# A change to a kernel

A Trainium2 kernel in raw Bass. Each change is traced through the code before it is run; then its result is given, and at the end why.

## The inputs

From the reference program:

~~~python
D_MODEL = 1024
BATCH = 1
SEQ = 1024
DEPTH = 2
CHUNK = 64
BRANCH_WIDTH = D_MODEL // 2
N_BRANCHES = 4
HEAD_DIM = 64
N_Q_HEADS = BRANCH_WIDTH // HEAD_DIM
N_KV_HEADS = 2
Q_PER_KV = N_Q_HEADS // N_KV_HEADS
KV_WIDTH = N_KV_HEADS * HEAD_DIM
WINDOW = 128
WINDOW_CHUNKS = WINDOW // CHUNK
ROPE_THETA = 10000.0
POOL_WINDOWS = (2, 4, 8, 16)
N_POOL_GROUPS = len(POOL_WINDOWS)
POOL_GROUP = BRANCH_WIDTH // N_POOL_GROUPS
SGU_CHUNK = 128
N_SGU_GROUPS = 4
SGU_GROUP = BRANCH_WIDTH // N_SGU_GROUPS
CONV_WIDTH = 31
EPS = 1e-6
_SIZES = (
    BRANCH_WIDTH, KV_WIDTH, KV_WIDTH, BRANCH_WIDTH,
    BRANCH_WIDTH, BRANCH_WIDTH,
    BRANCH_WIDTH, BRANCH_WIDTH, BRANCH_WIDTH,
    BRANCH_WIDTH, BRANCH_WIDTH, BRANCH_WIDTH,
    N_BRANCHES * D_MODEL,
)
IN_WIDTH = int(sum(_SIZES))
SPLIT_POINTS = tuple(int(v) for v in np.cumsum(_SIZES)[:-1])
kernel_name = "hybrid_parallel_gated_streaming_block"
_drawn_inputs = setup_inputs
def setup_inputs(seed: int = 0) -> dict:
    key = jax.random.key(seed)
    ks = jax.random.split(key, 20)
    f32 = jnp.float32
    nrm = lambda k, shape, s: jax.random.normal(k, shape, f32) * s
    L, W = DEPTH, BRANCH_WIDTH
    return {
        "x": nrm(ks[0], (BATCH, SEQ, D_MODEL), 1.0),
        "norm_g": 1.0 + nrm(ks[1], (L, D_MODEL), 0.05),
        "w_in": nrm(ks[2], (L, D_MODEL, IN_WIDTH), D_MODEL ** -0.5),
        "q_norm_g": 1.0 + nrm(ks[3], (L, HEAD_DIM), 0.05),
        "k_norm_g": 1.0 + nrm(ks[4], (L, HEAD_DIM), 0.05),
        "attn_sinks": nrm(ks[5], (L, N_Q_HEADS), 0.5),
        "pool_mix": nrm(ks[6], (L, N_POOL_GROUPS, POOL_GROUP, POOL_GROUP), POOL_GROUP ** -0.5),
        "pool_scale": 1.0 + nrm(ks[7], (L, W), 0.1),
        "sgu_ln_g": 1.0 + nrm(ks[8], (L, W), 0.05),
        "sgu_ln_b": nrm(ks[9], (L, W), 0.02),
        "sgu_w": nrm(ks[10], (L, N_SGU_GROUPS, SGU_CHUNK, SGU_CHUNK), SGU_CHUNK ** -0.5),
        "sgu_b": 1.0 + nrm(ks[11], (L, N_SGU_GROUPS, SGU_CHUNK), 0.1),
        "conv_w": nrm(ks[12], (L, CONV_WIDTH, W), CONV_WIDTH ** -0.5),
        "conv_b": nrm(ks[13], (L, W), 0.02),
        "conv_ln_g": 1.0 + nrm(ks[14], (L, W), 0.05),
        "conv_ln_b": nrm(ks[15], (L, W), 0.02),
        "w_branch": nrm(ks[16], (L, N_BRANCHES, W, D_MODEL), W ** -0.5),
        "w_out": nrm(ks[17], (L, D_MODEL, D_MODEL), D_MODEL ** -0.5),
    }
def setup_inputs(seed=0):
    import zlib
    import numpy as np
    out = dict(_drawn_inputs(seed))
    spreads = {}
    factors = {'q_norm_g': 8.0,
     'k_norm_g': 8.0,
     'attn_sinks': 8.0,
     'sgu_ln_g': 3.358,
     'sgu_ln_b': 7.84,
     'conv_b': 5.627,
     'conv_ln_g': 3.896,
     'conv_ln_b': 8.0}
    for name, (base, spread) in spreads.items():
        noise = np.random.default_rng([zlib.crc32(name.encode()), seed]).standard_normal(out[name].shape)
        drawn = base * np.exp(spread * noise) if base else spread * noise
        out[name] = __import__('jax').numpy.asarray(drawn.astype(out[name].dtype))
    for name, factor in factors.items():
        out[name] = (out[name] * factor).astype(out[name].dtype)
    return out
~~~

## The kernel

This version passes the check below. Parts that the changes do not touch are left out, as marked.

~~~python
from contextlib import ExitStack
import concourse.bass as bass
from concourse import mybir
from concourse.alu_op_type import AluOpType as ALU
F32 = mybir.dt.float32
F32R = mybir.dt.float32r
ACT = mybir.ActivationFunctionType
AX = mybir.AxisListType
ds = bass.ds
P = 128
LAYERS = 2
D = 1024
SEQ = 1024
W = 512
HD = 64
CHUNK = 64
NCHUNK = SEQ // CHUNK
KT = D // P
WT = W // P
TT = SEQ // P
HALF = 512
NQT = 4
NPAIRS = TT * 2
TAPS = 31
PADC = TAPS + 1
POOL_W = (2, 4, 8, 16)
POOL_PAD = 16
H_TILES = [(), (0, 1), (2, 3), (4, 5), (6, 7), (), (), ()]
EPS = 1e-6
SCALE = HD ** -0.5
NEG = -1e30
S_GLU, S_VS, S_U, S_QKV, S_ZC, S_MC, S_ZA, S_MA, S_P, S_ZB, S_MB, S_ZD, S_MD, S_OUT, STEPS = (
    0, 8, 12, 16, 22, 26, 42, 46, 62, 66, 70, 86, 90, 106, 122)
PAIR = STEPS // 2
def unit_bases():
    at, out = 0, {}
    for s in range(STEPS + 1):
        out[s] = at
        merge = any(a <= s < a + 16 for a in (S_MC, S_MA, S_MB, S_MD))
        at += 1 if merge and (s - S_MC) % 2 else 2
    return out
UB = unit_bases()
UNITS = UB[STEPS]
UK = 4
UW = UK * P
SLOTS = 4
RAWS = 2
C_G = 0
C_CW = C_G + KT
C_CB = C_CW + WT * TAPS
C_CLG = C_CB + WT
C_CLB = C_CLG + WT
C_PS = C_CLB + WT
C_SINK = C_PS + WT
C_N = C_SINK + 8
MAXS, NMAX, SDIFF, PSUM_, ESINK, DEN, RDEN = range(7)
R_G, R_B, R_BS, R_QK, R_N = 0, W, 2 * W, 3 * W, 3 * W + 2 * HD
def hybrid_block(nc, x, wstream, cols, rows, sgu_wt, pool_mix, rope, ident_in, mask_in, edge_in, out):
    ctx = ExitStack()
    with ctx:
        cursor = [(nc.sbuf_base + 63) // 64 * 64]
        def place(name, shape, dt, at=None):
            n = 4
            for v in shape[1:]:
                n *= v
            if at is None:
                at = cursor[0]
                cursor[0] = at + (n + 63) // 64 * 64
                assert cursor[0] <= nc.sbuf_usable_end, (name, cursor[0], nc.sbuf_usable_end)
            return nc.alloc_sbuf_tensor_at(name, shape, dt, offset=at)
        def sem(name):
            return ctx.enter_context(nc.semaphore(name))
        hhi = place("hhi", [P, KT, SEQ], F32R)
        hlo = place("hlo", [P, KT, SEQ], F32R)
        at_x = cursor[0]
        xm = place("xm", [P, KT, SEQ], F32)
        cosb = place("cosb", [P, TT, HD // 2], F32, at_x)
        sinb = place("sinb", [P, TT, HD // 2], F32, at_x + 1024)
# ... lines 79 to 82 left out
        rt1 = place("rt1", [P, W], F32, at_x + 26624)
        rt2 = place("rt2", [P, W], F32, at_x + 28672)
        at_b = cursor[0]
        bhi = place("bhi", [P, WT, SEQ], F32R)
        blo = place("blo", [P, WT, SEQ], F32R)
        rowb = place("rowb", [P, R_N], F32, at_b)
        sgt = place("sgt", [P, WT, P], F32, at_b + 7168)
        stmp = place("stmp", [P, SEQ], F32, at_b + 9216)
        diag = place("diag", [P, TT // 2, P], F32, at_b + 13312)
        htmp = place("htmp", [P, 2, HALF], F32, at_b + 15360)
        pmix = place("pmix", [P, WT, P], F32, at_b)
        edge = place("edge", [P, WT, POOL_PAD], F32, at_b + 2048)
        pool1 = place("pool1", [P, POOL_PAD + SEQ], F32, at_b + 2560)
        pool2 = place("pool2", [P, POOL_PAD + SEQ], F32, at_b + 2560 + 4160)
        pooled = place("pooled", [P, 2, SEQ], F32, at_b + 2560 + 8320)
        raw = place("raw", [P, RAWS, UW], F32)
        whi = place("whi", [P, SLOTS, UW], F32R)
        wlo = place("wlo", [P, SLOTS, UW], F32R)
        at_conv = cursor[0]
# ... lines 102 to 113 left out
        EV = [ev[:, p, POOL_PAD:POOL_PAD + SEQ] for p in range(2)]
        at_sums = cursor[0]
        sumsq = place("sumsq", [P, SEQ], F32)
        qs = place("qs", [P, 2, NQT, CHUNK], F32, at_sums)
        ks = place("ks", [P, 2, P], F32, at_sums + 2048)
# ... lines 119 to 124 left out
        mv = place("mv", [P, TT, 2], F32)
        allp = place("allp", [P, LAYERS + 1, C_N], F32)
        par = place("par", [P, C_N], F32)
        rms = place("rms", [P, TT // 2], F32)
        nsink = place("nsink", [P, 8], F32)
        epst = place("epst", [P, 1], F32)
        ones = place("ones", [P, P], F32)
        ident = place("ident", [P, P], F32)
        mask = place("mask", [P, 2, CHUNK], F32)
        acc = ctx.enter_context(nc.psum_tensor("acc", [P, 2, SEQ], F32))
        aux = ctx.enter_context(nc.psum_tensor("aux", [P, 2, SEQ], F32))
        const_loaded = sem("const_loaded")
        x_loaded = [sem(f"x_loaded{i}") for i in range(4)]
        x_copied = sem("x_copied")
        rows_loaded = sem("rows_loaded")
        mix_loaded = sem("mix_loaded")
        xin_loaded = sem("xin_loaded")
        x_stored = sem("x_stored")
        raw_loaded = [sem(f"raw_loaded{i}") for i in range(RAWS)]
        hi_split = sem("hi_split")
        unit_split = sem("unit_split")
        unit_used = sem("unit_used")
        acc_read = [sem(f"acc_read{p}") for p in range(2)]
        consts_made = sem("consts_made")
        par_ready = sem("par_ready")
        tok_summed = sem("tok_summed")
# ... lines 151 to 192 left out
        mix_hi = sem("mix_hi")
        mix_ready = sem("mix_ready")
        xsq_ready = sem("xsq_ready")
        xsq_added = sem("xsq_added")
        rope_loaded = sem("rope_loaded")
        settled = sem("settled")
        block = ctx.enter_context(nc.Block())
        def used(L, s, k=0):
            return L * UNITS + (UB[s] + k)
        def settle(eng):
            eng.sem_inc(settled, 1)
        def wait_read(eng, L, s, more=0):
            eng.wait_ge(acc_read[s % 2], L * PAIR + more + (s // 2 + 2))
        @block.sync
        def _(sp):
            for t, src in ((allp, cols), (ident, ident_in), (mask, mask_in)):
                sp.dma_start(t[:], src).then_inc(const_loaded, 16)
            sp.dma_start(raw[:, 0, :], wstream[0]).then_inc(raw_loaded[0], 16)
            for q in range(4):
                t, k0 = q // 2, (q % 2) * UK
                for k in range(k0, k0 + UK):
                    sp.dma_start(xm[:, k, t * HALF:(t + 1) * HALF],
                                 x[k * P:(k + 1) * P, t * HALF:(t + 1) * HALF]).then_inc(x_loaded[q], 16)
            sp.dma_start(raw[:, 1, :], wstream[1]).then_inc(raw_loaded[1], 16)
            with sp.Fori(1, LAYERS * UNITS // RAWS) as b:
                for i in range(RAWS):
                    sp.wait_ge(unit_split, b * RAWS + (i - RAWS + 1))
                    sp.dma_start(raw[:, i, :], wstream[b * RAWS + i]).then_inc(raw_loaded[i], 16)
        @block.gpsimd
        def _(pool):
            def split(i, loads, n, first):
                pool.wait_ge(raw_loaded[i % RAWS], loads * 16)
                if not first:
                    pool.wait_ge(unit_used, n - (SLOTS - 1))
                    settle(pool)
                nc.gpsimd.tensor_scalar(whi[:, i, :], raw[:, i % RAWS, :], 1.0, 0.0, ALU.mult,
                                        ALU.add).then_inc(hi_split, 1)
                pool.wait_ge(hi_split, n + 1)
                nc.gpsimd.tensor_tensor(wlo[:, i, :], raw[:, i % RAWS, :],
                                        whi[:, i, :].bitcast(F32), ALU.subtract).then_inc(unit_split, 1)
            for i in range(SLOTS):
                split(i, i // RAWS + 1, i, True)
            with pool.Fori(1, LAYERS * UNITS // SLOTS) as b:
                for i in range(SLOTS):
                    split(i, b * (SLOTS // RAWS) + (i // RAWS + 1), b * SLOTS + i, False)
        @block.tensor
        def _(pe):
            def unit(L, u, slot, kbase, p, src, first, last, halves=(0, 1), done=1):
                hi, lo = src
                pe.wait_ge(unit_split, L * UNITS + u + 1)
                for k in range(UK):
                    wh = whi[:, slot, k * P:(k + 1) * P]
                    wl = wlo[:, slot, k * P:(k + 1) * P]
                    for n, (w, m) in enumerate(((wh, hi), (wh, lo), (wl, hi))):
                        for t in halves:
                            mm = nc.tensor.matmul(
                                acc[:, p, t * HALF:(t + 1) * HALF], w,
                                m[:, kbase + k, t * HALF:(t + 1) * HALF],
                                start=first and k == 0 and n == 0,
                                stop=last and k == UK - 1 and n == 2)
                if done:
                    mm.then_inc(unit_used, done)
            H = (hhi, hlo)
            B = (bhi, blo)
            def project(L, s, between=None, su=0, sr=0, halves=(0, 1), mixed=None):
                p = s % 2
                pe.wait_ge(acc_read[p], L * PAIR + sr + (s // 2 + 1))
                if mixed is not None:
                    pe.wait_ge(mix_ready, L * 2 * KT + (mixed * KT + UK))
                unit(L, UB[s] + su, UB[s] % SLOTS, 0, p, H, True, False, halves)
                if between:
                    between()
                if mixed is not None:
                    pe.wait_ge(mix_ready, L * 2 * KT + (mixed * KT + KT))
                unit(L, UB[s] + 1 + su, (UB[s] + 1) % SLOTS, UK, p, H, False, True, halves)
            def projects(L, s0, n, halves=(0, 1), mixed=None):
                with pe.Fori(0, n // 2) as it:
                    for i in range(2):
                        project(L, s0 + i, None, it * 4, it, halves, mixed)
            def first_tiles(L):
                for n in range(4):
                    p, k = n // 2, n % 2
                    if k == 0:
                        pe.wait_ge(acc_read[p], L * PAIR + 1)
                    pe.wait_ge(h_ready, L * 2 * KT + (k + 1) * UK)
                    unit(L, n, n, k * UK, p, H, k == 0, k == 1, (0,), 0)
                    if n < 2:
                        (token_sums, spread)[n](L * 2 + 1, 1)
                for n, count in ((0, 1), (2, 0), (1, 2), (3, 1)):
                    p, k = n // 2, n % 2
                    pe.wait_ge(h_ready, L * 2 * KT + (KT + (k + 1) * UK))
                    unit(L, n, n, k * UK, p, H, k == 0, k == 1, (1,), count)
            def token_sums(stage, t):
                pe.wait_ge(xsq_added, stage * KT + KT)
                for n in range(TT // 2):
                    mm = nc.tensor.matmul(aux[:, 0, n:n + 1], sumsq[:, t * HALF + n * P:t * HALF + (n + 1) * P],
                                          ones[:, 0:1], start=True, stop=True)
                mm.then_inc(tok_summed, 1)
            def spread(stage, t):
                pe.wait_ge(rms_diag, stage + 1)
                nc.tensor.matmul(aux[:, 1, t * HALF:(t + 1) * HALF], ones[:],
                                 diag[:].rearrange("p n c -> p (n c)"),
                                 start=True, stop=True).then_inc(rms_spread, 1)
            def merge(L, s0, nb, attention=None):
                with pe.Fori(0, 2) as it:
                    for i in range(4):
# ... lines 299 to 309 left out
            def turn(L, n, prev):
                p = n % 2
                prev()
                for t in range(TT):
                    mm = nc.tensor.transpose(aux[:, p, t * P:(t + 1) * P],
                                             EV[p][:, t * P:(t + 1) * P], ident[:])
                mm.then_inc(turned, 1)
            def turn_v(L, j):
                def prev():
                    wait_read(pe, L, S_VS + j)
                    if j >= 2:
                        pe.wait_ge(turn_read, L * 10 + (j - 1))
                turn(L, j, prev)
            def turn_qkv(L, j):
                def prev():
                    wait_read(pe, L, S_QKV + j)
                    if j >= 2:
                        pe.wait_ge(rot_read, L * 5 + (j - 1))
                    else:
                        pe.wait_ge(sgu_read, L * 4 + 4)
                turn(L, 4 + j, prev)
            def turn_rot(L, j):
                pe.wait_ge(roped, L * 5 + (j + 1))
                for t in range(TT):
                    mm = nc.tensor.transpose(aux[:, j % 2, t * P:(t + 1) * P],
                                             rot[:, j % 2, t * P:(t + 1) * P], ident[:])
                mm.then_inc(rot_turned, 1)
            def attention(L):
                def stage(which, it, i):
                    n0 = L * KT + it * 4 + i
                    if which == 0:
# ... lines 341 to 369 left out
            def ones_sum(src, p, done):
                for t in range(2):
                    mm = nc.tensor.matmul(aux[:, p, t * HALF:(t + 1) * HALF], ones[:],
                                          src[:, t * HALF:(t + 1) * HALF], start=True, stop=True)
                mm.then_inc(done, 1)
            def pool_mix_tile(L, j):
                pe.wait_ge(pooled_ready, L * WT + (j + 1))
                if j >= 2:
                    pe.wait_ge(ob_ready, L * WT + (j - 1))
                for t in range(2):
                    mm = nc.tensor.matmul(aux[:, j % 2, t * HALF:(t + 1) * HALF], pmix[:, j, :],
                                          pooled[:, j % 2, t * HALF:(t + 1) * HALF],
                                          start=True, stop=True)
                mm.then_inc(pool_mixed, 1)
            pe.wait_ge(const_loaded, 48)
            pe.wait_ge(consts_made, 1)
            def sgu_mix(L, groups):
                if groups[0] == 0:
                    pe.wait_ge(vs_ready, L + 1)
                    pe.wait_ge(turn_read, L * 10 + 4)
                for g in groups:
                    if g >= 2:
                        pe.wait_ge(sgu_read, L * 4 + (g - 1))
                    for n in range(TT):
                        mm = nc.tensor.matmul(aux[:, g % 2, n * P:(n + 1) * P],
                                              vs[:, n, g * P:(g + 1) * P], sgt[:, g, :],
                                              start=True, stop=True)
                    mm.then_inc(sgu_mixed, 1)
            token_sums(0, 0)
            spread(0, 0)
            with pe.Fori(0, LAYERS) as L:
# ... lines 401 to 432 left out
                def conv_mean():
                    pe.wait_ge(conv_summed, L + 1)
                    pe.wait_ge(ob_ready, L * 4 + 4)
                    ones_sum(sumsq, 0, d_mean)
                project(L, S_ZD, conv_mean)
                project(L, S_ZD + 1)
                pe.wait_ge(d_sumsq, L + 1)
                ones_sum(sumsq, 1, d_var)
                project(L, S_ZD + 2)
                project(L, S_ZD + 3)
                merge(L, S_MD, 4)
                projects(L, S_OUT, KT, (0,), 0)
                project(L, S_OUT + KT, lambda: token_sums(L * 2 + 2, 0), halves=(1,), mixed=1)
                project(L, S_OUT + KT + 1, lambda: spread(L * 2 + 2, 0), halves=(1,), mixed=1)
                projects(L, S_OUT + KT + 2, KT - 2, (1,), 1)
        out_v = out.rearrange("(k p) t -> p k t", p=P)
        @block.scalar
        def _(act):
            def evac(L, s, dst, func, su=0):
                act.wait_ge(unit_used, L * UNITS + UB[s + 1] + su)
                nc.scalar.activation(dst, acc[:, s % 2, :], func).then_inc(acc_read[s % 2], 1)
            def take_z(L, zi, s0, i, it=0):
                act.wait_ge(z_taken, L * 12 + it * 2 + (zi * 4 + i + 1))
                evac(L, s0 + i, EV[(s0 + i) % 2], ACT.Silu, it * 4)
            def gates(L, s0, n_taken):
                if n_taken:
                    act.wait_ge(z_taken, L * 12 + n_taken + 2)
                with act.Fori(0, KT) as d:
                    act.wait_ge(acc_read[1], L * PAIR + d + (s0 // 2 + 1))
                    act.wait_ge(unit_used, L * UNITS + d * 3 + (UB[s0] + 2))
                    nc.scalar.activation(EV[0], acc[:, 0, :], ACT.Sigmoid).then_inc(acc_read[0], 1)
            def rms_stage(stage):
                act.wait_ge(tok_summed, stage + 1)
                nc.scalar.activation(rms[:], aux[:, 0, 0:TT // 2], ACT.Sqrt, bias=epst[:],
                                     scale=1.0 / D).then_inc(rms_root, 1)
            def h_rounded(stage, t, k, it=0):
                act.wait_ge(h_scaled, stage * KT + it + (k + 1))
                settle(act)
                nc.scalar.activation(hhi[:, ds(it + k, 1), t * HALF:(t + 1) * HALF], htmp[:, k % 2, :],
                                     ACT.Copy).then_inc(h_hi, 1)
            act.sem_inc(acc_read[0], 1)
            act.sem_inc(acc_read[1], 1)
            act.sem_inc(z_taken, 2)
            act.sem_inc(o_ready, 1)
            act.wait_ge(const_loaded, 48)
            act.wait_ge(consts_made, 1)
            for n in range(2 * KT):
                t, k = n // KT, n % KT
                if k % UK == 0:
                    act.wait_ge(x_loaded[n // UK], 16 * UK)
                if n >= 2:
                    act.wait_ge(xsq_added, n - 1)
                nc.scalar.activation(EV[n % 2][:, 0:HALF], xm[:, k, t * HALF:(t + 1) * HALF],
                                     ACT.Square).then_inc(xsq_ready, 1)
                if n == KT + 1:
                    rms_stage(0)
                if n >= KT + 2 and n % 2:
                    h_rounded(0, 0, n - KT - 3)
                    h_rounded(0, 0, n - KT - 2)
            h_rounded(0, 0, KT - 2)
            h_rounded(0, 0, KT - 1)
            act.dma_start(out, x).then_inc(x_copied, 16)
            with act.Fori(0, LAYERS) as L:
                nc.scalar.activation(par[:], allp[:].rearrange("p l n -> p (l n)")[:, ds(L * C_N, C_N)],
                                     ACT.Copy).then_inc(par_ready, 1)
                rms_stage(L * 2 + 1)
                with act.Fori(0, KT // 2) as it:
                    for i in range(2):
                        h_rounded(L * 2 + 1, 1, i, it * 2)
                act.dma_start(rowb[:], rows[ds(L, 1), :].partition_broadcast(P)).then_inc(rows_loaded, 16)
                act.dma_start(sgt[:], sgu_wt[ds(L, 1)]).then_inc(rows_loaded, 16)
                act.wait_ge(h_ready, L * 2 * KT + 2 * KT)
                act.dma_start(cosb[:], rope[0]).then_inc(rope_loaded, 16)
                act.dma_start(sinb[:], rope[1]).then_inc(rope_loaded, 16)
                with act.Fori(0, WT) as j:
                    act.wait_ge(acc_read[1], L * PAIR + j + 1)
                    act.wait_ge(unit_used, L * UNITS + j * 4 + 2)
                    nc.scalar.activation(EV[0], acc[:, 0, :], ACT.Sigmoid).then_inc(acc_read[0], 1)
                act.wait_ge(acc_read[1], L * PAIR + (S_VS // 2 + 1))
                for j in range(4):
                    if j >= 2:
                        act.wait_ge(turned, L * 10 + (j - 1))
                    evac(L, S_VS + j, EV[j % 2], ACT.Copy)
                for j in range(4):
                    evac(L, S_U + j, oc[:, j, :], ACT.Copy)
# ... lines 518 to 521 left out
                def take_turned(j):
                    act.wait_ge(turned, L * 10 + (j + 5))
                    if j == 5:
                        nc.scalar.activation(vt[:], aux[:, 1, :], ACT.Copy).then_inc(turn_read, 1)
                        return
                    if j:
                        act.wait_ge(roped, L * 5 + j)
                    nc.scalar.activation(tok[:], aux[:, j % 2, :], ACT.Copy)
                    nc.scalar.activation(sqt[:], aux[:, j % 2, :], ACT.Square).then_inc(turn_read, 1)
                    act.wait_ge(qk_meansq, L * 5 + (j + 1))
                    nc.scalar.activation(stq[:, 1, :], stq[:, 0, :], ACT.Sqrt, bias=epst[:],
                                         scale=1.0 / HD).then_inc(qk_root, 1)
                def take_rotated(j):
                    act.wait_ge(rot_turned, L * 5 + (j + 1))
                    dst = kt[:] if j == NQT else qo[:, j, :]
                    nc.scalar.activation(dst, aux[:, j % 2, :], ACT.Copy).then_inc(rot_read, 1)
# ... lines 538 to 547 left out
                def stage_qk(m, prev):
                    for e in range(2):
                        nc.scalar.activation(qs[:, e, :, :],
                                             qo[:, :, ds(m * P + e * CHUNK, CHUNK)], ACT.Copy)
                    nc.scalar.activation(ks[:, 0, 0:CHUNK], kt[:, ds(m * P, CHUNK)], ACT.Copy)
                    nc.scalar.activation(ks[:, 0, CHUNK:P], kt[:, ds(prev * CHUNK, CHUNK)], ACT.Copy)
                    nc.scalar.activation(ks[:, 1, :], kt[:, ds(m * P, P)], ACT.Copy).then_inc(staged, 1)
# ... lines 555 to 561 left out
                with act.Fori(0, 2) as it:
                    for i in range(4):
# ... lines 564 to 579 left out
                        act.wait_ge(acc_read[1], L * PAIR + it * 4 + (s // 2 + 1))
                        act.wait_ge(unit_used, L * UNITS + it * 12 + (UB[s] + 2))
                        nc.scalar.activation(EV[0], acc[:, 0, :], ACT.Sigmoid).then_inc(acc_read[0], 1)
                wait_read(act, L, S_ZA - 1)
                with act.Fori(0, 2) as it:
                    for i in range(2):
                        take_z(L, 1, S_ZA, i, it)
                gates(L, S_MA, 8)
                act.wait_ge(unit_used, used(L, S_P))
                act.dma_start(pmix[:], pool_mix[ds(L, 1)]).then_inc(mix_loaded, 16)
                act.dma_start(edge[:], edge_in).then_inc(mix_loaded, 16)
                wait_read(act, L, S_P - 1)
                def take_mixed(j):
                    act.wait_ge(pool_mixed, L * WT + (j + 1))
                    nc.scalar.activation(oc[:, j, :], aux[:, j % 2, :], ACT.Copy,
                                         scale=par[:, C_PS + j:C_PS + j + 1]).then_inc(ob_ready, 1)
# ... lines 596 to 619 left out
                for j in range(WT):
                    act.wait_ge(d_normed, L * WT + (j + 1))
                    nc.scalar.activation(csq[:, j, :], conv[:, j, PADC:PADC + SEQ], ACT.Silu,
                                         bias=par[:, C_CLB + j:C_CLB + j + 1],
                                         scale=par[:, C_CLG + j:C_CLG + j + 1]).then_inc(d_act, 1)
                evac(L, S_ZD + 3, oc[:, 3, :], ACT.Silu)
                act.wait_ge(gated, L * 16 + 16)
                act.wait_ge(x_copied, 16)
                act.dma_start(xin[:], out_v).then_inc(xin_loaded, 16)
                gates(L, S_MD, 0)
                for t in range(2):
                    with act.Fori(0, KT) as d:
                        act.wait_ge(merged, L * (KT + 1) + d + 1 + t)
                        settle(act)
                        nc.scalar.activation(hhi[:, ds(d, 1), t * HALF:(t + 1) * HALF],
                                             xm[:, ds(d, 1), t * HALF:(t + 1) * HALF],
                                             ACT.Copy).then_inc(mix_hi, 1)
                def new_x(t, i, it=0):
                    s = S_OUT + t * KT + i
                    here = xm[:, ds(it * 2 + i, 1), t * HALF:(t + 1) * HALF]
                    act.wait_ge(acc_read[i % 2], L * PAIR + it + (s // 2 + 2))
                    act.dma_start(out_v[:, ds(it * 2 + i, 1), t * HALF:(t + 1) * HALF],
                                  here).then_inc(x_stored, 16)
                    act.wait_ge(xsq_added, L * 2 * KT + it * 2 + (2 * KT + t * KT + i - 1))
                    settle(act)
                    nc.scalar.activation(EV[i % 2][:, 0:HALF], here, ACT.Square).then_inc(xsq_ready, 1)
                with act.Fori(0, KT // 2) as it:
                    for i in range(2):
                        new_x(0, i, it)
                rms_stage(L * 2 + 2)
                for d in range(KT):
                    new_x(1, d)
                    for k in H_TILES[d]:
                        h_rounded(L * 2 + 2, 0, k)
                act.wait_ge(x_stored, L * (32 * KT) + 32 * KT)
        @block.vector
        def _(dve):
            def mul(out, a, b):
                return nc.vector.tensor_tensor(out, a, b, ALU.mult)
            def add(out, a, b):
                return nc.vector.tensor_tensor(out, a, b, ALU.add)
            def gate_tile(L, src, z, j_src, j_dst):
                mul(src[:, ds(j_src, 1), :], z, src[:, ds(j_src, 1), :]).then_inc(z_taken, 1)
                split_tile(src[:, ds(j_src, 1), :], j_dst)
            def split_tile(tile, j):
                dve.drain()
                nc.vector.tensor_copy(bhi[:, ds(j, 1), :], tile)
                dve.drain()
                nc.vector.tensor_tensor(blo[:, ds(j, 1), :], tile, bhi[:, ds(j, 1), :].bitcast(F32),
                                        ALU.subtract).then_inc(gated, 1)
            def rms_invert(stage):
                rms_diagonals(stage)
                rms_everywhere(stage)
            def rms_diagonals(stage):
                dve.wait_ge(rms_root, stage + 1)
                nc.vector.reciprocal(rms[:], rms[:])
                dve.drain()
                mul(diag[:], ident[:].unsqueeze(1).to_broadcast([P, TT // 2, P]),
                    rms[:].unsqueeze(2).to_broadcast([P, TT // 2, P])).then_inc(rms_diag, 1)
            def rms_everywhere(stage):
                dve.wait_ge(rms_spread, stage + 1)
                settle(dve)
            def h_scale(gains, t, k, it=0):
                nc.vector.scalar_tensor_tensor(
                    out=htmp[:, k % 2, :], in0=xm[:, ds(it + k, 1), t * HALF:(t + 1) * HALF],
                    scalar=allf[:, ds(gains + it + (C_G + k), 1)], in1=aux[:, 1, t * HALF:(t + 1) * HALF],
                    op0=ALU.mult, op1=ALU.mult).then_inc(h_scaled, 1)
            def h_rest(stage, t, k, it=0):
                dve.wait_ge(h_hi, stage * KT + it + (k + 1))
                here = (slice(None), ds(it + k, 1), slice(t * HALF, (t + 1) * HALF))
                nc.vector.tensor_tensor(hlo[here], htmp[:, k % 2, :], hhi[here].bitcast(F32),
                                        ALU.subtract).then_inc(h_ready, 1)
            def square_added(n, t, i):
                dve.wait_ge(xsq_ready, n)
                half = sumsq[:, t * HALF:(t + 1) * HALF]
                add(half, half, EV[i][:, 0:HALF]).then_inc(xsq_added, 1)
                dve.drain()
            allf = allp[:].rearrange("p l n -> p (l n)")
            def gate_loop(L, src, s0):
                with dve.Fori(0, 2) as it:
                    for i in range(2):
                        s = s0 + i
                        dve.wait_ge(acc_read[i], L * PAIR + it + (s // 2 + 2))
                        gate_tile(L, src, EV[i], it * 2 + i, it * 2 + i)
            def merge_tile(L, s0, d, tmp, done=None):
                dve.drain()
                dve.wait_ge(acc_read[0], L * PAIR + d + (s0 // 2 + 2))
                dve.wait_ge(unit_used, L * UNITS + d * 3 + (UB[s0] + 3))
                if tmp is None:
                    mul(xm[:, ds(d, 1), :], EV[0], acc[:, 1, :]).then_inc(acc_read[1], 1)
                    return
                mul(tmp, EV[0], acc[:, 1, :]).then_inc(acc_read[1], 1)
                dve.drain()
                last = add(xm[:, ds(d, 1), :], xm[:, ds(d, 1), :], tmp)
                if done is not None:
                    last.then_inc(done, 1)
            convf = conv[:].rearrange("p s t -> p (s t)")
            SW = PADC + SEQ
            def conv_merge(L, s0, j0):
                with dve.Fori(0, 2) as it:
                    for i in range(4):
                        o = convf[:, ds(it * SW + (j0 * SW + PADC), SEQ)]
                        for k in range(8 * i, min(8 * i + 8, TAPS)):
                            h = convf[:, ds(it * SW + ((j0 + 1) * SW + PADC - (TAPS - 1) + k), SEQ)]
                            w = par[:, ds(it * TAPS + (C_CW + j0 * TAPS + k), 1)]
                            if k == 0:
                                nc.vector.tensor_scalar(o, h, w, par[:, ds(it + (C_CB + j0), 1)],
                                                        ALU.mult, ALU.add)
                            else:
                                nc.vector.scalar_tensor_tensor(out=o, in0=h, scalar=w, in1=o,
                                                               op0=ALU.mult, op1=ALU.add)
                            dve.drain()
                        merge_tile(L, s0, it * 4 + i, oc[:, 0, :])
            for t in (ev[:, :, 0:POOL_PAD], conv[:, :, 0:PADC], sumsq[:]):
                nc.vector.memset(t, 0.0)
            nc.vector.memset(ones[:], 1.0)
            nc.vector.memset(epst[:], EPS)
            dve.drain()
            nc.vector.memset(st[:], 0.0).then_inc(consts_made, 1)
            for n in range(2 * KT):
                square_added(n + 1, n // KT, n % 2)
                if n == KT + 1:
                    rms_invert(0)
                    h_scale(0, 0, 0)
                    h_scale(0, 0, 1)
                if n >= KT + 3 and n % 2:
                    for k in (n - KT - 3, n - KT - 2):
                        h_rest(0, 0, k)
                    dve.drain()
                    for k in (n - KT - 1, n - KT):
                        h_scale(0, 0, k)
            for k in (KT - 2, KT - 1):
                h_rest(0, 0, k)
            dve.drain()
            with dve.Fori(0, LAYERS) as L:
                rms_invert(L * 2 + 1)
                h_scale(L * C_N, 1, 0)
                h_scale(L * C_N, 1, 1)
                with dve.Fori(0, KT // 2 - 1) as it:
                    for i in range(2):
                        h_rest(L * 2 + 1, 1, i, it * 2)
                        dve.drain()
                        h_scale(L * C_N, 1, i + 2, it * 2)
                h_rest(L * 2 + 1, 1, KT - 2)
                h_rest(L * 2 + 1, 1, KT - 1)
                dve.wait_ge(par_ready, L + 1)
                nc.vector.tensor_scalar(nsink[:], par[:, C_SINK:C_SINK + 8], -1.0, None, ALU.mult)
                with dve.Fori(0, WT) as j:
                    dve.wait_ge(acc_read[0], L * PAIR + j + 2)
                    dve.wait_ge(unit_used, L * UNITS + j * 4 + 4)
                    mul(convf[:, ds(j * SW + (SW + PADC), SEQ)], acc[:, 1, :],
                        EV[0]).then_inc(acc_read[1], 1)
                for j in range(4):
                    dve.wait_ge(turned, L * 10 + (j + 1))
# ... lines 774 to 815 left out
                for j in range(5):
# ... lines 817 to 821 left out
                    nc.vector.tensor_reduce(stq[:, 0, :], sqt[:].rearrange("p (n d) -> p n d", d=HD),
                                            AX.X, ALU.add).then_inc(qk_meansq, 1)
                    dve.wait_ge(qk_root, L * 5 + (j + 1))
                    nc.vector.reciprocal(stq[:, 1, :], stq[:, 1, :])
# ... lines 826 to 838 left out
                    dve.drain()
                    add(r4[:, :, :, 1, :], f1, f2).then_inc(roped, 1)
                gate_loop(L, oc, S_ZC)
                with dve.Fori(0, 2) as it:
# ... lines 843 to 886 left out
                for j, w in enumerate(POOL_W):
# ... lines 888 to 909 left out
                    nc.vector.tensor_tensor(pooled[:, j % 2, 0:POOL_PAD], pooled[:, j % 2, 0:POOL_PAD],
                                            EV[j % 2][:, 0:POOL_PAD], ALU.subtract).then_inc(pooled_ready, 1)
                dve.wait_ge(ob_ready, L * WT + WT)
                settle(dve)
# ... lines 914 to 917 left out
                dve.drain()
                add(sumsq[:], sumsq[:], cv[3]).then_inc(conv_summed, 1)
                dve.wait_ge(d_mean, L + 1)
                for j in range(WT):
                    nc.vector.scalar_tensor_tensor(out=cv[j], in0=aux[:, 0, :], scalar=-1.0 / W,
                                                   in1=cv[j], op0=ALU.mult,
                                                   op1=ALU.add).then_inc(d_centred, 1)
                dve.wait_ge(d_squared, L * WT + 2)
                add(sumsq[:], csq[:, 0, :], csq[:, 1, :])
# ... lines 927 to 930 left out
                dve.wait_ge(d_squared, L * WT + 4)
                add(sumsq[:], sumsq[:], csq[:, 3, :]).then_inc(d_sumsq, 1)
                dve.wait_ge(d_root, L + 1)
                nc.vector.reciprocal(cv[WT], cv[WT])
                dve.drain()
                for j in range(WT):
                    mul(cv[j], cv[j], cv[WT]).then_inc(d_normed, 1)
                nc.vector.memset(sumsq[:], 0.0)
                dve.wait_ge(unit_used, used(L, S_ZD))
                for j in range(WT):
                    wait_read(dve, L, S_ZD + j)
                    dve.wait_ge(d_act, L * WT + (j + 1))
                    mul(csq[:, j, :], csq[:, j, :], oc[:, j, :])
                    split_tile(csq[:, j:j + 1, :], j)
                with dve.Fori(0, KT - 1) as d:
                    merge_tile(L, S_MD, d, cv[WT], merged)
                def mix_rest(t, d):
                    dve.wait_ge(mix_hi, L * 2 * KT + d + (t * KT + 1))
                    here = (slice(None), ds(d, 1), slice(t * HALF, (t + 1) * HALF))
                    nc.vector.tensor_tensor(hlo[here], xm[here], hhi[here].bitcast(F32),
                                            ALU.subtract).then_inc(mix_ready, 1)
                dve.drain()
                with dve.Fori(0, KT - 1) as d:
                    mix_rest(0, d)
                dve.wait_ge(acc_read[0], L * PAIR + (KT - 1 + S_MD // 2 + 2))
                dve.wait_ge(unit_used, used(L, S_MD + 2 * KT))
                for t in range(2):
                    here = (slice(None), slice(t * HALF, (t + 1) * HALF))
                    last = mul(cv[WT][here], EV[0][here], acc[:, 1, t * HALF:(t + 1) * HALF])
                    if t == 1:
                        last.then_inc(acc_read[1], 1)
                    dve.drain()
                    add(xm[:, KT - 1, t * HALF:(t + 1) * HALF], xm[:, KT - 1, t * HALF:(t + 1) * HALF],
                        cv[WT][here]).then_inc(merged, 1)
                mix_rest(0, KT - 1)
                with dve.Fori(0, KT) as d:
                    mix_rest(1, d)
                def new_x(t, i, it=0, between=None):
                    s = S_OUT + t * KT + i
                    dve.wait_ge(unit_used, L * UNITS + it * 4 + UB[s + 1])
                    here = (slice(None), ds(it * 2 + i, 1), slice(t * HALF, (t + 1) * HALF))
                    add(xm[here], acc[:, i % 2, t * HALF:(t + 1) * HALF],
                        xin[here]).then_inc(acc_read[i % 2], 1)
                    if between:
                        between()
                    square_added(L * 2 * KT + it * 2 + (2 * KT + t * KT + i + 1), t, i % 2)
                dve.wait_ge(xin_loaded, L * 16 + 16)
                settle(dve)
                with dve.Fori(0, KT // 2) as it:
                    for i in range(2):
                        new_x(0, i, it)
                rms_diagonals(L * 2 + 2)
                for d in range(KT):
                    def scale_next():
                        if d == 1:
                            rms_everywhere(L * 2 + 2)
                        for k in H_TILES[d]:
                            h_scale(L * C_N + C_N, 0, k)
# ... lines 989 to 992 left out
def column_tiles():
    names = ["q", "k", "v", "za", "p", "zb", "u", "vs", "zc", "ga", "gb", "zd"]
    sizes = [W, P, P, W, W, W, W, W, W, W, W, W]
    at = dict(zip(names, [sum(sizes[:i]) for i in range(len(sizes))]))
    return at, sum(sizes)
def kernel(**inputs):
# ... lines 999 to 1003 left out
    def pair_cols(base, j):
        return np.concatenate([np.arange(base + j * HD, base + (j + 1) * HD),
                               np.arange(base + (j + 4) * HD, base + (j + 5) * HD)])
    def plain(base, j):
        return np.arange(base + j * P, base + (j + 1) * P)
    def units(w):
        k = w.shape[0] // W
        return w.reshape(k, UK, P, P).transpose(0, 2, 1, 3).reshape(k, P, UW)
# ... lines 1012 to 1015 left out
        def proj(cols):
            stream.append(units(w_in[:, cols]))
        def merge(n):
            wb = w_br[n][perm] if n == 0 else w_br[n]
            for d in range(KT):
                proj(plain(merge0 + n * D, d))
                stream.append(units(wb[:, d * P:(d + 1) * P]))
# ... lines 1023 to 1047 left out
    wstream = np.ascontiguousarray(np.concatenate(stream))
    assert wstream.shape[0] == LAYERS * UNITS
    def tiles(v):
        return np.moveaxis(v.reshape(*v.shape[:-1], -1, P), -1, 0)
# ... lines 1052 to 1082 left out
    args = [nc.dram_tensor(k, v.shape, mybir.dt.from_np(v.dtype), kind="ExternalInput").ap()
            for k, v in arrays.items()]
    res = nc.dram_tensor("out", (D, SEQ), F32, kind="ExternalOutput").ap()
# ... lines 1086 to 1089 left out
~~~

## The check

Each version is built for the chip and then run in the instruction-level simulator with its race detector on. The run must end, and the outputs must be finite and agree with the reference within bounds. A version can fail by a data race, a semaphore race, a deadlock, NaN or inf, wrong values, a read of memory that it has not written, or a refusal by the build. The simulator fills memory that was never written with NaN and refuses most reads of bytes that still belong to an earlier tile. The race detector takes semaphore waits and drains, with what follows from them, as order. Queue order serves between TensorE's matmuls and transposes, except in the row-tile case below; on another engine it does not order a compute instruction's write after an earlier compute instruction's read, whatever the distance. It also counts as data races, when nothing orders them, two engines on one PSUM bank and 32-partition quadrant, reads included; two matmuls from different row tiles of one tiling mode into one bank and quadrant; and two Pool instructions in which different Q7 cores both read or both write the same 16 partitions, the cores being counted from each operand's start partition. A wait on an engine's compute instruction covers its earlier compute instructions. Most reads of SBUF or PSUM bytes last written under another tensor's name are refused, padding included.

## Change 1, to the kernel above

~~~diff
--- before.py
+++ after.py
@@ -45,6 +45,7 @@
 UW = UK * P
 SLOTS = 4
 RAWS = 2
+HTMP = 4
 C_G = 0
 C_CW = C_G + KT
 C_CB = C_CW + WT * TAPS
@@ -89,7 +90,7 @@
         sgt = place("sgt", [P, WT, P], F32, at_b + 7168)
         stmp = place("stmp", [P, SEQ], F32, at_b + 9216)
         diag = place("diag", [P, TT // 2, P], F32, at_b + 13312)
-        htmp = place("htmp", [P, 2, HALF], F32, at_b + 15360)
+        htmp = place("htmp", [P, HTMP, HALF], F32, at_b + 15360)
         pmix = place("pmix", [P, WT, P], F32, at_b)
         edge = place("edge", [P, WT, POOL_PAD], F32, at_b + 2048)
         pool1 = place("pool1", [P, POOL_PAD + SEQ], F32, at_b + 2560)
@@ -134,7 +135,7 @@
         acc = ctx.enter_context(nc.psum_tensor("acc", [P, 2, SEQ], F32))
         aux = ctx.enter_context(nc.psum_tensor("aux", [P, 2, SEQ], F32))
         const_loaded = sem("const_loaded")
-        x_loaded = [sem(f"x_loaded{i}") for i in range(4)]
+        x_loaded = [sem(f"x_loaded{i}") for i in range(KT)]
         x_copied = sem("x_copied")
         rows_loaded = sem("rows_loaded")
         mix_loaded = sem("mix_loaded")
@@ -207,13 +208,13 @@
         def _(sp):
             for t, src in ((allp, cols), (ident, ident_in), (mask, mask_in)):
                 sp.dma_start(t[:], src).then_inc(const_loaded, 16)
-            sp.dma_start(raw[:, 0, :], wstream[0]).then_inc(raw_loaded[0], 16)
-            for q in range(4):
-                t, k0 = q // 2, (q % 2) * UK
-                for k in range(k0, k0 + UK):
-                    sp.dma_start(xm[:, k, t * HALF:(t + 1) * HALF],
-                                 x[k * P:(k + 1) * P, t * HALF:(t + 1) * HALF]).then_inc(x_loaded[q], 16)
-            sp.dma_start(raw[:, 1, :], wstream[1]).then_inc(raw_loaded[1], 16)
+            for n in range(2 * KT):
+                t, k = n // KT, n % KT
+                sp.dma_start(xm[:, k, t * HALF:(t + 1) * HALF],
+                             x[k * P:(k + 1) * P, t * HALF:(t + 1) * HALF]).then_inc(x_loaded[n // 2], 16)
+                if n == KT - 1:
+                    for i in range(RAWS):
+                        sp.dma_start(raw[:, i, :], wstream[i]).then_inc(raw_loaded[i], 16)
             with sp.Fori(1, LAYERS * UNITS // RAWS) as b:
                 for i in range(RAWS):
                     sp.wait_ge(unit_split, b * RAWS + (i - RAWS + 1))
@@ -232,6 +233,13 @@
                                         whi[:, i, :].bitcast(F32), ALU.subtract).then_inc(unit_split, 1)
             for i in range(SLOTS):
                 split(i, i // RAWS + 1, i, True)
+                if i == RAWS - 1:
+                    pool.wait_ge(consts_made, 1)
+                    for n in range(KT, 2 * KT):
+                        pool.wait_ge(xsq_ready, n + 1)
+                        pool.wait_ge(xsq_added, n)
+                        nc.gpsimd.tensor_tensor(sumsq[:, HALF:SEQ], sumsq[:, HALF:SEQ],
+                                                EV[n % 2][:, 0:HALF], ALU.add).then_inc(xsq_added, 1)
             with pool.Fori(1, LAYERS * UNITS // SLOTS) as b:
                 for i in range(SLOTS):
                     split(i, b * (SLOTS // RAWS) + (i // RAWS + 1), b * SLOTS + i, False)
@@ -454,10 +462,10 @@
             def take_z(L, zi, s0, i, it=0):
                 act.wait_ge(z_taken, L * 12 + it * 2 + (zi * 4 + i + 1))
                 evac(L, s0 + i, EV[(s0 + i) % 2], ACT.Silu, it * 4)
-            def gates(L, s0, n_taken):
+            def gates(L, s0, n_taken, d0=0, d1=KT):
                 if n_taken:
                     act.wait_ge(z_taken, L * 12 + n_taken + 2)
-                with act.Fori(0, KT) as d:
+                with act.Fori(d0, d1) as d:
                     act.wait_ge(acc_read[1], L * PAIR + d + (s0 // 2 + 1))
                     act.wait_ge(unit_used, L * UNITS + d * 3 + (UB[s0] + 2))
                     nc.scalar.activation(EV[0], acc[:, 0, :], ACT.Sigmoid).then_inc(acc_read[0], 1)
@@ -468,7 +476,7 @@
             def h_rounded(stage, t, k, it=0):
                 act.wait_ge(h_scaled, stage * KT + it + (k + 1))
                 settle(act)
-                nc.scalar.activation(hhi[:, ds(it + k, 1), t * HALF:(t + 1) * HALF], htmp[:, k % 2, :],
+                nc.scalar.activation(hhi[:, ds(it + k, 1), t * HALF:(t + 1) * HALF], htmp[:, k % HTMP, :],
                                      ACT.Copy).then_inc(h_hi, 1)
             act.sem_inc(acc_read[0], 1)
             act.sem_inc(acc_read[1], 1)
@@ -476,29 +484,27 @@
             act.sem_inc(o_ready, 1)
             act.wait_ge(const_loaded, 48)
             act.wait_ge(consts_made, 1)
-            for n in range(2 * KT):
+            def x_squared(n):
                 t, k = n // KT, n % KT
-                if k % UK == 0:
-                    act.wait_ge(x_loaded[n // UK], 16 * UK)
+                act.wait_ge(x_loaded[n // 2], 32)
                 if n >= 2:
                     act.wait_ge(xsq_added, n - 1)
                 nc.scalar.activation(EV[n % 2][:, 0:HALF], xm[:, k, t * HALF:(t + 1) * HALF],
                                      ACT.Square).then_inc(xsq_ready, 1)
-                if n == KT + 1:
-                    rms_stage(0)
-                if n >= KT + 2 and n % 2:
-                    h_rounded(0, 0, n - KT - 3)
-                    h_rounded(0, 0, n - KT - 2)
-            h_rounded(0, 0, KT - 2)
-            h_rounded(0, 0, KT - 1)
+            for n in range(KT):
+                x_squared(n)
+            rms_stage(0)
+            for k in range(KT):
+                h_rounded(0, 0, k)
+                x_squared(KT + k)
             act.dma_start(out, x).then_inc(x_copied, 16)
             with act.Fori(0, LAYERS) as L:
                 nc.scalar.activation(par[:], allp[:].rearrange("p l n -> p (l n)")[:, ds(L * C_N, C_N)],
                                      ACT.Copy).then_inc(par_ready, 1)
                 rms_stage(L * 2 + 1)
-                with act.Fori(0, KT // 2) as it:
-                    for i in range(2):
-                        h_rounded(L * 2 + 1, 1, i, it * 2)
+                with act.Fori(0, KT // HTMP) as it:
+                    for i in range(HTMP):
+                        h_rounded(L * 2 + 1, 1, i, it * HTMP)
                 act.dma_start(rowb[:], rows[ds(L, 1), :].partition_broadcast(P)).then_inc(rows_loaded, 16)
                 act.dma_start(sgt[:], sgu_wt[ds(L, 1)]).then_inc(rows_loaded, 16)
                 act.wait_ge(h_ready, L * 2 * KT + 2 * KT)
@@ -626,14 +632,18 @@
                 act.wait_ge(gated, L * 16 + 16)
                 act.wait_ge(x_copied, 16)
                 act.dma_start(xin[:], out_v).then_inc(xin_loaded, 16)
-                gates(L, S_MD, 0)
-                for t in range(2):
-                    with act.Fori(0, KT) as d:
+                gates(L, S_MD, 0, 0, KT - 1)
+                def mix_rounded(t, d0, d1):
+                    with act.Fori(d0, d1) as d:
                         act.wait_ge(merged, L * (KT + 1) + d + 1 + t)
                         settle(act)
                         nc.scalar.activation(hhi[:, ds(d, 1), t * HALF:(t + 1) * HALF],
                                              xm[:, ds(d, 1), t * HALF:(t + 1) * HALF],
                                              ACT.Copy).then_inc(mix_hi, 1)
+                mix_rounded(0, 0, KT - 1)
+                gates(L, S_MD, 0, KT - 1, KT)
+                mix_rounded(0, KT - 1, KT)
+                mix_rounded(1, 0, KT)
                 def new_x(t, i, it=0):
                     s = S_OUT + t * KT + i
                     here = xm[:, ds(it * 2 + i, 1), t * HALF:(t + 1) * HALF]
@@ -681,14 +691,21 @@
                 settle(dve)
             def h_scale(gains, t, k, it=0):
                 nc.vector.scalar_tensor_tensor(
-                    out=htmp[:, k % 2, :], in0=xm[:, ds(it + k, 1), t * HALF:(t + 1) * HALF],
+                    out=htmp[:, k % HTMP, :], in0=xm[:, ds(it + k, 1), t * HALF:(t + 1) * HALF],
                     scalar=allf[:, ds(gains + it + (C_G + k), 1)], in1=aux[:, 1, t * HALF:(t + 1) * HALF],
                     op0=ALU.mult, op1=ALU.mult).then_inc(h_scaled, 1)
             def h_rest(stage, t, k, it=0):
                 dve.wait_ge(h_hi, stage * KT + it + (k + 1))
                 here = (slice(None), ds(it + k, 1), slice(t * HALF, (t + 1) * HALF))
-                nc.vector.tensor_tensor(hlo[here], htmp[:, k % 2, :], hhi[here].bitcast(F32),
+                nc.vector.tensor_tensor(hlo[here], htmp[:, k % HTMP, :], hhi[here].bitcast(F32),
                                         ALU.subtract).then_inc(h_ready, 1)
+            def h_group(gains, stage, t, it=0):
+                dve.drain()
+                for k in range(HTMP + 2):
+                    if k < HTMP:
+                        h_scale(gains, t, k, it)
+                    if k >= 2:
+                        h_rest(stage, t, k - 2, it)
             def square_added(n, t, i):
                 dve.wait_ge(xsq_ready, n)
                 half = sumsq[:, t * HALF:(t + 1) * HALF]
@@ -736,32 +753,15 @@
             nc.vector.memset(epst[:], EPS)
             dve.drain()
             nc.vector.memset(st[:], 0.0).then_inc(consts_made, 1)
-            for n in range(2 * KT):
-                square_added(n + 1, n // KT, n % 2)
-                if n == KT + 1:
-                    rms_invert(0)
-                    h_scale(0, 0, 0)
-                    h_scale(0, 0, 1)
-                if n >= KT + 3 and n % 2:
-                    for k in (n - KT - 3, n - KT - 2):
-                        h_rest(0, 0, k)
-                    dve.drain()
-                    for k in (n - KT - 1, n - KT):
-                        h_scale(0, 0, k)
-            for k in (KT - 2, KT - 1):
-                h_rest(0, 0, k)
-            dve.drain()
+            for n in range(KT):
+                square_added(n + 1, 0, n % 2)
+            rms_invert(0)
+            for k in range(0, KT, HTMP):
+                h_group(0, 0, 0, k)
             with dve.Fori(0, LAYERS) as L:
                 rms_invert(L * 2 + 1)
-                h_scale(L * C_N, 1, 0)
-                h_scale(L * C_N, 1, 1)
-                with dve.Fori(0, KT // 2 - 1) as it:
-                    for i in range(2):
-                        h_rest(L * 2 + 1, 1, i, it * 2)
-                        dve.drain()
-                        h_scale(L * C_N, 1, i + 2, it * 2)
-                h_rest(L * 2 + 1, 1, KT - 2)
-                h_rest(L * 2 + 1, 1, KT - 1)
+                with dve.Fori(0, KT // HTMP) as it:
+                    h_group(L * C_N, L * 2 + 1, 1, it * HTMP)
                 dve.wait_ge(par_ready, L + 1)
                 nc.vector.tensor_scalar(nsink[:], par[:, C_SINK:C_SINK + 8], -1.0, None, ALU.mult)
                 with dve.Fori(0, WT) as j:
~~~

### Trace

1. The hunks, in order.
- `HTMP = 4`; `htmp` grows from 2 to 4 slots of 2048 bytes, at `at_b + 15360`.
- `x_loaded` becomes 8 semaphores, one per pair of x loads.
- Sync queue: the x loads come first, with raw 0 and 1 after the eighth.
- Pool: after split 1 it adds the squares n = 8..15 into `sumsq[:, HALF:SEQ]`, raising `xsq_added`.
- ACT: `gates` takes a range; `h_rounded` uses `k % HTMP`; the prologue is reordered; the stage loop takes groups of 4.
- ACT at S_MD: gates 0..6, then `mix_rounded(0, 0..6)`, then gate 7, then the remaining roundings. Touches `hhi`, `xm`, `EV[0]`, acc bank pair 0, `merged`, `mix_hi`.
- DVE: `h_group` replaces the hand-written schedule; squares 8..15 leave DVE.

2. `htmp` space. It now spans `at_b` + 15360..23552. `bhi` and `blo` hold 32768 bytes from `at_b`, so no total grows. `diag` ends at 15360 and `stmp` at 13312. The new overlap is the first 7168 bytes of `blo`. Could stage 2 write it while TensorE still reads `blo` for S_MD? Before any `new_x`, DVE passes `dve.wait_ge(unit_used, used(L, S_MD + 2 * KT))`, which follows the last merge unit. Closed there. Later `blo` writes come after the `h_rest` waits on `h_hi` and the drain in `split_tile`.

3. x loads. `x_loaded[n // 2]` gets 16 from each of two DMAs, and ACT waits for 32. The Trainium skill's DMA page says only the full count means that all data landed; 32 is full for both. n = 15 uses index 7 of 8. Raw 0 and 1 each raise their own semaphore by 16, and `split` waits 16. Closed.

4. Pool adds. The operands are F32 in SBUF, starting at partition 0, legal for Pool. First trip, n = 8: `xsq_ready >= 9` and `xsq_added >= 8`, the latter from DVE's eight adds. Trip n = 9 waits 9, its own previous add, so the read of `sumsq` is ordered by a completion. Last trip n = 15 waits 16 and 15. Who zeroes this half? The DVE memset, covered by `pool.wait_ge(consts_made, 1)`.

5. Can two engines' increments of `xsq_added` meet one wait? DVE gives 1..8, and Pool's first add waits for 8. Pool gives 9..16. DVE's next increment comes in layer 0's `new_x`, after `rms_invert(1)`, reached through `token_sums(1, 1)`, which waits 16. The sequence is total. Closed.

6. `EV` reuse. `x_squared(10)` overwrites `EV[0]` after `xsq_added >= 9`, the Pool add of n = 8. The first layer's Sigmoid follows `rms_stage(1)`, hence count 16. Closed.

7. Could the prologue lock? ACT: squares 0..7, root, then h 0, square 8, h 1, square 9, h 2, square 10. Square 10 needs Pool's add 8, which needs only square 8 and the raw loads. DVE issues scale 0, 1, 2, rest 0, scale 3, rest 1, rest 2, rest 3, each rest needing one earlier `h_hi`. TensorE unit 0 needs `h_ready >= 4`, then 16 adds, and no Pool add depends on unit 0. Pool splits units 2 and 3 afterwards. No cycle.

8. `h_group` slots. Second group, slot 0: ACT's read of the old slot is covered by `h_hi >= 4` in rest 3, and DVE's reads by `dve.drain()` at the start. Rest k reads DVE's own scale through `h_scaled`, then `h_hi`. `it` is 0 and 4, so `k % HTMP` stays right. The drain lines of the stage 2L+2 tail are left out; more slots do not tighten reuse there.

9. S_MD on ACT: progress. `merged` gets 7 from the loop and 2 from tile 7. `mix_rounded(0, 0..6)` waits 1..7 in layer 0, available before gate 7. DVE runs `mix_rest(0, 0..6)` on `mix_hi` 1..7, then waits for gate 7's `acc_read[0]`. `mix_rounded(0, 7)` waits 8; `mix_rounded(1, 7)` waits 9. No lock.

10. S_MD on ACT: what does `mix_rounded` overwrite? `hhi[:, d, 0:HALF]`. The gate projection of each merge tile reads the H pair, all eight k tiles, as `H = (hhi, hlo)`. The body of `merge` is partly left out, but printed waits fix its unit order: the gate of tile d is complete at `d * 3 + (UB[s0] + 2)`, and its branch at `d * 3 + (UB[s0] + 3)`. So gate 7's two units are complete only at UB[S_MD] + 23, after branch 6 at UB[S_MD] + 21.

11. In the old order ACT finished `gates` through d = 7, with `unit_used >= UB[S_MD] + 23`, before any `hhi` write. That wait closed every S_MD read of h. DVE's `hlo` writes inherited it through `mix_hi`.

12. In the new order, what has ACT waited for at `mix_rounded(0, 0)`? Gate 6: `unit_used >= UB[S_MD] + 20`. Then `merged >= 1`. Even at d = 6, `merged >= 7` brings only DVE's tile 6, whose wait is `unit_used >= UB[S_MD] + 21`. Both are below 23. `settle(act)` only increments `settled`; it waits for nothing. DVE's drain concerns DVE alone.

13. Could TensorE be forced the other way? Its gate 7 project may start once gate 6 has released accumulator 0 through `acc_read[0]`, and it has no need of `mix_hi`. TensorE reads `hhi` tiles 0..7 for gate 7 while ACT, free after the same Sigmoid, writes tile 0 with the mixed value. DVE's `mix_rest(0, d)` likewise writes `hlo` tiles 0..6 against the same reads, gated only by `mix_hi`. The first wait covering gate 7 is now in the second `gates` call, after seven overwrites. Followed to an unordered write against a read, in both layers.

14. Weighing. The prologue, Pool adds and slots all close. The fault is certain in structure: ACT writes `hhi` and DVE writes `hlo` with no order against TensorE's gate 7 reads in S_MD. If the overwrite lands first, gate 7 would also use wrong h values, but that depends on timing; the missing order does not. The forecast is a data race, first met at layer 0's S_MD tail.

Verdict before the run: it fails with a data race (chance of passing: 4 in 100).

### Result

The version failed with a data race.

~~~text
RaceCondition: Single-core race (core 0)
READ(hhi_49) without proper synchronization with prior op WRITE(hhi_49) which is Activation instruction #289, but this READ is only synchronized with Activation instructions through #288.
Prior Instruction I-5552 : ACT Activation out=[dt.float32r@hhi_49_set:R[Activation_tmp_5550][[8192, 128], [1, 512]]] in=[dt.float32@xm_51_set:R[Activation_tmp_5548][[8192, 128], [1, 512]], 0, 1, 0] func=ActivationFunctionType.Copy  update:S[mix_hi]++1
Current Instruction I-4292 :  PE Matmult wait:S[unit_split]>=R[PE_tmp_4289] out=[dt.float32@acc_set:[[2048, 128], [1, 512]]] in=[dt.float32r@hhi_49_set:[[8192, 128], [1, 512]], dt.float32r@whi_73_set+512:[[2048, 128], [1, 128]]] start_tensor_calc=True stop_tensor_calc=False tile_size=(128, 128) tile_position=(0, 0) 
~~~

## Trying a fix

Steps 10 to 13 found this. PE I-4292 reads `hhi` from `whi` +512, slot 1, matching gate 7 (unit 177, mod 4). The write is I-5552, which raises `mix_hi`. The read is ordered only through Activation #288; the write is #289.

~~~diff
--- before.py
+++ after.py
@@ -634,4 +634,5 @@
                 act.dma_start(xin[:], out_v).then_inc(xin_loaded, 16)
                 gates(L, S_MD, 0, 0, KT - 1)
+                act.wait_ge(unit_used, used(L, S_MD + 2 * KT - 1))
                 def mix_rounded(t, d0, d1):
                     with act.Fori(d0, d1) as d:
~~~

The new wait asks for UB[S_MD] + 23, so both units of gate 7 are complete before any rounding writes `hhi`; the `hlo` writes inherit it through `mix_hi`. Gate 7 needs only gate 6's release, already given, and the old order waited for the same count, so no lock should appear. The early roundings stay ahead of gate 7's Sigmoid. The risk is a fault hidden later, likely in the left-out tail with four `htmp` slots. Chance of passing: 88 in 100.

The patched version passed the check.

The run confirms that one wait closes the race in both layers; it was not run on a chip. It is a cure: count 179 of each layer's 212 units follows gate 7's last matmul. No rounding can now overlap gate 7's matmuls, but the order of roundings before its Sigmoid stays. "Gate 7 needs only gate 6's release" is false: `unit` also has `pe.wait_ge(unit_split, L * UNITS + u + 1)`. The feared fault in the `htmp` tail did not appear. No other printed place needs mending.

## Why change 1 failed

Rule, from the code and the check: an overwrite needs a wait or drain that covers the other engine's last read, and no semaphore gave one here. Formerly `gates` ran through gate 7 and reached its completion count before ACT's first rounding, which protected `hhi` directly and `hlo` through `mix_hi`.

The Trainium skill's overview says engines run in parallel and synchronize only through semaphores, so on a chip gate 7 could read mixed values (not run).

The trace in hindsight. The trace found the real cause. Steps 10 to 13 decided it and, recounted, they stand. Step 2 is loose, since the old `htmp` already covered the first 3072 bytes of `blo` and only bytes 3072 to 7168 are newly overlapped. Step 7's "which needs only square 8 and the raw loads" is too short: Pool's add 8 also waits for `consts_made` and, by `pool.wait_ge(xsq_added, n)`, for DVE's eight adds. Those adds need only squares 0 to 7, so its "No cycle" holds. The result settles what the left-out body of `merge` kept open, whether any unprinted order kept gate 7's read apart from ACT's write: the checker found none. The DVE `hlo` half of the finding is not named by the message; the patched version orders it through the same ACT wait. Step 10 rests partly on the left-out body of `merge`, and inferred the unit order from printed waits, which the slot in the message bears out.

To carry over. When an in-place overwrite is moved ahead of the last iteration of a loop, check whether that iteration's wait was the one that covered the other engine's final reads of the buffer. Compare the count then held with the count at which those reads complete.
